# A change to a kernel

A Trainium2 kernel in raw Bass. Each change is traced through the code before it is run; then its result is given, and at the end why.

## The inputs

From the reference program:

~~~python
D_MODEL = 1024
BATCH = 1
SEQ = 256
DEPTH = 1
DEC_BATCH = 1
DEC_SEQ = 64
PAST_LEN = 256
CHUNK = 64
EPS = 1e-6
MLSTM_HEADS = 4
MLSTM_HEAD_DIM = D_MODEL // MLSTM_HEADS
MLSTM_WIDTH = MLSTM_HEADS * MLSTM_HEAD_DIM
CONV_W = 4
GMLP_GROUPS = 4
GMLP_WIDTH = D_MODEL
GMLP_GROUP_DIM = GMLP_WIDTH // GMLP_GROUPS
GMLP_CHUNK = 128
N_MEM = 256
MEM_HEADS = 4
MEM_HEAD_DIM = D_MODEL // MEM_HEADS
MEM_WIDTH = MEM_HEADS * MEM_HEAD_DIM
N_BRANCH = 3
N_GROUPS = 4
EXPERTS_PER_GROUP = 8
N_EXPERTS = N_GROUPS * EXPERTS_PER_GROUP
TOP_K = 2
D_EXPERT = 256
IN_COLS = 4 * MLSTM_WIDTH + 2 * MLSTM_HEADS + 2 * GMLP_WIDTH + MEM_WIDTH + N_BRANCH * D_MODEL
kernel_name = "hybrid_mlstm_gmlp_memattn_hmoe_step"
~~~

The reference program's inputs, by name, type and shape:

~~~text
x_prompt: float32 [1, 256, 1024]
x_sample: float32 [1, 64, 1024]
mem_prompt: float32 [1, 256, 1024]
cache_mem_k: float32 [1, 1, 256, 4, 256]
cache_mem_v: float32 [1, 1, 256, 4, 256]
state_mlstm_C: float32 [1, 1, 4, 256, 256]
state_mlstm_n: float32 [1, 1, 4, 256]
state_mlstm_m: float32 [1, 1, 4]
state_mlstm_conv: float32 [1, 1, 3, 2048]
norm_mix_g: float32 [1, 1024]
w_in: float32 [1, 1024, 10248]
mlstm_i_b: float32 [1, 4]
mlstm_f_b: float32 [1, 4]
mlstm_conv_w: float32 [1, 4, 2048]
mlstm_conv_b: float32 [1, 2048]
mlstm_norm_g: float32 [1, 1024]
gmlp_norm_g: float32 [1, 1024]
gmlp_norm_b: float32 [1, 1024]
gmlp_w_s: float32 [1, 4, 128, 128]
gmlp_b_s: float32 [1, 4, 128]
mem_norm_g: float32 [1, 1024]
w_mem_k: float32 [1, 1024, 1024]
w_mem_v: float32 [1, 1024, 1024]
w_br_mlstm: float32 [1, 1024, 1024]
w_br_gmlp: float32 [1, 1024, 1024]
w_br_mem: float32 [1, 1024, 1024]
w_out: float32 [1, 1024, 1024]
norm_moe_g: float32 [1, 1024]
w_router_group: float32 [1, 1024, 4]
b_router_group: float32 [1, 4]
w_router_expert: float32 [1, 1024, 32]
b_router_expert: float32 [1, 32]
w_exp_gate: float32 [1, 32, 1024, 256]
w_exp_up: float32 [1, 32, 1024, 256]
w_exp_down: float32 [1, 32, 256, 1024]
norm_final_g: float32 [1024]
~~~

## The kernel

This version passes the check below. Parts that the changes do not touch are left out, as marked.

~~~python
import numpy as np
from contextlib import ExitStack
import concourse.bass as bass
from concourse import mybir
FP32 = mybir.dt.float32
FP32R = mybir.dt.float32r
I32 = mybir.dt.int32
U32 = mybir.dt.uint32
ALU = mybir.AluOpType
ACT = mybir.ActivationFunctionType
AX = mybir.AxisListType
D = 1024
KC = D // 128
TP, TS = 256, 64
T = TP + TS
TILES = [(0, 128), (128, 128), (256, 64)]
H, HD = 4, 256
CW = 4
NMEM = 256
G, EPG, DE = 4, 8, 256
E = G * EPG
GW = EPG + 2
EPS = 1e-6
QSCALE = HD ** -0.5
RING = 2
UW = 2048
RAWW = (CW - 1) + TP + (CW - 1) + TS
SRAW = CW - 1 + TP
CONVW = RAWW - (CW - 1)
WTW = TP + 128 + TS
SLOTS = 128
LEVELS = -(-T // SLOTS)
NS = 8
STREAM = []
# ... lines 35 to 39 left out
NU = len(STREAM)
AT = {what: u for u, what in enumerate(STREAM)}
ROWS_AT = {5: 1, 9: 2, 17: 3}
WEIGHTS_AT = {0: 0, 7: 1, 11: 2, 19: 3}
ROUND_AT = {1: 0, 5: 1, 6: 2, 8: 3, 10: 4}
REST_AT = {1: 0, 5: 1, 10: 4}
NO_ROW = 512
ROOT_SEED = 1597463007.0
QK0, V0, O0, I0, F0, U0, GV0, MQ0, GATE0 = 0, 2048, 3072, 4096, 4100, 4104, 5128, 6152, 7176
LOGITS_AT = {(2, 0): (0, 1), (3, 0): (2, 3), (3, 2): (4,)}
RES_ORDER = ((0, 1, 2), (0, 1, 2), (0, 1, 2), (2, 0, 1))
P_MIX, P_MEM, P_MOE, P_HN, P_CW, P_CB, P_ALL = 0, 8, 16, 24, 32, 96, 112
def make_steps():
    units, steps = [], []
    def step(kind, *args, ring="ms", eng="D", **kw):
        steps.append(dict(kind=kind, args=args, ring=ring, eng=eng, **kw))
    def unit(*what):
        units.append(what)
        return len(units) - 1
    step("gains")
    for i in range(2):
        for half in range(2):
# ... lines 62 to 118 left out
    def event():
        if events:
            f, h = events.pop(0)
            f(h)
# ... lines 123 to 127 left out
    def branch_out(b, w, ev=lambda: None):
        for u in range(4):
            ng = unit("w_in", GATE0 + b * D + u * 256)
            nb = unit(w, u * 256)
            for c in (2 * u, 2 * u + 1):
                step("gate", b, c, ring="pj", eng="A", unit=ng, last=c % 2 == 1)
            for c in (2 * u, 2 * u + 1):
                step("br", b, c, ring="pj", eng="D", unit=nb, last=c % 2 == 1)
                ev()
# ... lines 137 to 173 left out
STEPS, UNITS = make_steps()
NBANK = {"pj": 4, "ms": 4, "hx": 3}
# ... lines 176 to 186 left out
def build_kernel(nc, ins, outs):
    I, O = ins, outs
    ctx = ExitStack()
    with ctx:
        def sb(name, shape, dt=FP32):
            return ctx.enter_context(nc.sbuf_tensor(name, shape, dt))
        def sem(name):
            return ctx.enter_context(nc.semaphore(name))
        place = [0]
        ARENA = 48544
        ARENA_AT = 229344 - 4 * ARENA
        arena = nc.alloc_sbuf_tensor_at("arena", [128, ARENA], FP32, offset=ARENA_AT, align_bytes=32)
        def rounded(name, off, *dims):
            return nc.alloc_sbuf_tensor_at(name, [128, *dims], FP32R, offset=ARENA_AT + 4 * off, align_bytes=32)
        def at(off, *dims):
            n = int(np.prod(dims))
            assert off + n <= ARENA, (off, n)
            v = arena[:, off:off + n]
            if len(dims) == 2:
                v = v.rearrange("p (a b) -> p a b", b=dims[1])
            elif len(dims) == 3:
                v = v.rearrange("p (a b c) -> p a b c", b=dims[1], c=dims[2])
            elif len(dims) == 4:
                v = v.rearrange("p (a b c d) -> p a b c d", b=dims[1], c=dims[2], d=dims[3])
            return v
        def region(n):
            place[0] += n
            return place[0] - n
        x_tm = at(region(3 * D), 3, D)
        XN0 = region(2 * KC * T)
        xn_r = rounded("xn_r", XN0, 2, KC, T)
        XS = region(3 * D)
        xs_tm = at(XS, 3, D)
        h_tm = at(XS, 3, D)
        R_IG, R_F, R_AB, R_EX, R_LF, R_BC, R_A, R_M, R_MM = range(9)
# ... lines 222 to 240 left out
        def take(*dims):
            v = at(off[0], *dims)
            off[0] += int(np.prod(dims))
            return v
# ... lines 245 to 250 left out
        B0 = place[0]
# ... lines 252 to 281 left out
        SLOT_AT = (BR0, XN0, Q0, Q0 + 2 * UW, RING0, SP0, SP0 + 2 * UW, B0 + 2 * UW)
# ... lines 283 to 289 left out
        squares = x_tm
        xg = [rounded(f"xg{k}", B0 + k * 2 * KC * SLOTS, KC, 2, SLOTS) for k in range(2)]
        og = rounded("og", B0 + 2 * KC * G * SLOTS, 3, G, SLOTS)
        off[0] = B0 + 2 * KC * G * SLOTS + 3 * G * SLOTS
        pone_r = rounded("pone_r", off[0], 2, 3, G * GW)
        take(2, 3, G * GW)
        weights = take(3, G * GW)
# ... lines 297 to 316 left out
        before = sb("before", [128, 128])
# ... lines 318 to 351 left out
        cnt = sb("cnt", [1, 8])
        comb = sb("comb", [128, G, GW])
        more = sb("more", [1, 1], I32)
        tokf = sb("tokf", [128, 3, 2])
        tokid = sb("tokid", [128, 3, 2], FP32R)
        slot_token = sb("slot_token", [128, G], U32)
        slot_out = sb("slot_out", [128, G], U32)
        gpk = sb("gpk", [128, KC])
        spread_rows = nc.dram_tensor("gate_rows", (H, T + TS + 1), FP32, kind="Internal").ap()
        x_rows = nc.dram_tensor("x_rows", (T, D), FP32, kind="Internal").ap()
        pj = ctx.enter_context(nc.psum_tensor("pj", [128, 4, 512], FP32))
        ms = ctx.enter_context(nc.psum_tensor("ms", [128, 4, 512], FP32))
        BANKS = {"pj": pj, "ms": ms, "hx": ms}
# ... lines 365 to 373 left out
        ready = {"pj": sem("pj_ready"), "ms": sem("ms_ready"), "hx": sem("hx_ready")}
        freed = {(r, e): sem(f"{r}_evacuated_{e}") for r in ("pj", "ms", "hx") for e in "AD"}
# ... lines 376 to 397 left out
        s_nfg, s_gpk = sem("nf_g_loaded"), sem("moe_gain_loaded")
        s_lgx, s_lge, s_route, s_pone = sem("router_arg"), sem("router_exp"), sem("routed"), sem("expert_weights_split")
        s_tokid, s_rows = sem("token_numbers"), sem("x_rows_written")
        s_logits, s_lgT, s_more = sem("logits_summed"), sem("logits_scaled"), sem("levels_counted")
# ... lines 402 to 408 left out
        m_hi, m_lo, m_used = sem("unit_high"), sem("unit_rest"), sem("unit_used")
        m_onehot, m_slot, m_index = sem("token_onehots"), sem("slot_tokens_summed"), sem("slot_tokens_copied")
        m_row, m_rowT, m_xgh, m_xgl = [sem(f"slot_rows_loaded{k}") for k in range(G)], sem("slot_rows_T"), sem("slot_x_high"), sem("slot_x_rest")
        m_comb, m_combined = sem("slot_weights_summed"), sem("slot_weights_copied")
        m_outrow = sem("slot_output_rows_ready")
# ... lines 414 to 422 left out
        NPJ, NMS = len(_ring_steps["pj"]), len(_ring_steps["ms"])
        def done(*name):
            s = _by_name[name]
            return freed[s["ring"], s["eng"]], s["evacuated"]
        def until(engine, semaphore, value):
            if not isinstance(value, int) or value > 0:
                engine.wait_ge(semaphore, value)
        def loaded(lv, u):
            return m_full[u % NS], 32 * (u // NS + 1) + 32 * len(range(u % NS, NU, NS)) * lv
        def bank_of(s):
            return BANKS[s["ring"]][:, s["at"] % NBANK[s["ring"]], :]
# ... lines 434 to 515 left out
        def _(pe):
            mm, tr = nc.tensor.matmul, nc.tensor.transpose
            def project(s, out_rows, out_cols, pairs):
                for k, (l, r) in enumerate(pairs):
                    last = mm(bank_of(s)[0:out_rows, 0:out_cols], l, r, start=k == 0, stop=k == len(pairs) - 1)
                return last
            def keep_busy(count):
                for _ in range(count):
                    mm(pj[:, 1, 0:128], ident[:, :], ident[:, :], start=True, stop=True)
            PARTS = ((0, 0), (0, 1), (1, 0))
            def project_samples(s, x_s, w):
                for k in range(KC):
                    for q in range(2):
                        last = mm(bank_of(s)[:, 0:256], x_s[:, k, :, :], w[:, q, k, :], start=k + q == 0, stop=k == KC - 1 and q == 1)
                return last
            def project_parts(s, out_rows, out_cols, pairs):
                return project(s, out_rows, out_cols, [pairs(k, p, q) for k in range(KC) for p, q in PARTS])
            for s in STEPS:
# ... lines 534 to 743 left out
                    for i in range(3):
                        last = mm(b[:, 0:G], ones128[:, :], ohg[:, i, :], start=i == 0, stop=i == 2)
                last.then_inc(ready[s["ring"]], 1)
                if kind == "totals":
                    keep_busy(2)
            def slot_tokens(lv):
                until(pe, m_xgl, 2 * G * lv)
                if isinstance(lv, int):
                    pe.wait_ge(s_tokid, 1)
                for g in range(G):
                    pe.wait_ge(m_onehot, G * lv + g + 1)
                    b = pj[:, 0, :] if g else ms[:, 3, :]
                    for i in range(3):
                        last = mm(b[:, 2 * g:2 * g + 2], og[:, i, g, :], tokid[:, i, :], start=i == 0, stop=i == 2)
                    if g in (0, G - 1):
                        last.then_inc(m_slot, 1)
            def slot_rows_T(lv, g):
                if g == 0:
                    until(pe, m_yadd, 2 * G * lv)
                else:
                    pe.wait_ge(m_xgl, 2 * (G * lv + g))
                if g == 1:
                    for e in "AD":
                        pe.wait_ge(freed["hx", e], _seen["hx", e])
                if g >= 2:
                    pe.wait_ge(m_combined, 2 * (G * lv + g))
                pe.wait_ge(m_row[g], 16 * lv + 16)
                banks = pj if g == 0 else ms
                cols_of = xrow[:, g % 3, :].rearrange("s (p k) -> s k p", k=KC)
                for half in range(2):
                    for k in range(4):
                        last = tr(banks[:, 2 + half, k * 128:(k + 1) * 128], cols_of[:, 4 * half + k, :], ident[:, :])
                    last.then_inc(m_rowT, 1)
            def slot_weights(lv, g):
                if g == 0:
                    pe.wait_ge(s_pone, 1)
                    until(pe, m_htl, E * lv)
                else:
                    pe.wait_ge(m_xgl, 2 * (G * lv + g) + 2)
                out = ms[:, 2 if g else 0, 0:2 * GW].rearrange("s (q e) -> s q e", q=2)
                for i in range(3):
                    last = mm(out, og[:, i, g, :], pone_r[:, :, i, g * GW:(g + 1) * GW], start=i == 0, stop=i == 2)
                last.then_inc(m_comb, 1)
            def gate_up(lv, x, part):
                u, g = AT[x, part], x // EPG
                k0 = 0
                if part == "A":
                    until(pe, m_hid, E * lv + x - 1)
                else:
                    k0 = 4
                if x == 0 and part == "A":
                    pe.wait_ge(m_index, 2 * lv + 2)
                    pe.wait_ge(m_outrow, 2 * lv + 2)
                pe.wait_ge(m_lo, NU * lv + u + 1)
                w = w_r[u % NS].rearrange("p a (h k n) -> p a k h n", h=2, n=DE)
                order = [(k, xp, wp) for k in range(4) for xp, wp in PARTS]
                if x % EPG == 0:
                    order = [(k, 0, wp) for k in range(4) for wp in range(2)] + [(k, 1, 0) for k in range(4)]
                for j, (k, xp, wp) in enumerate(order):
                    if x % EPG == 0 and j < 8 and wp == 0:
                        pe.wait_ge(m_xgh, KC * (G * lv + g) + k0 + k + 1)
                    if x % EPG == 0 and j == 8:
                        pe.wait_ge(m_xgl, 2 * (G * lv + g) + (1 if part == "A" else 2))
                    last = mm(pj[:, x % 2, :].rearrange("p (h n) -> p h n", h=2), xg[g % 2][:, k0 + k, xp, :], w[:, wp, k, :, :],
                              start=k0 + j == 0, stop=k0 == 4 and j == 11)
                last.then_inc(m_used, 1)
            def hidden_T(lv, x):
                pe.wait_ge(m_hid, E * lv + x + 1)
                until(pe, m_htl, E * lv + x - 1)
                if x == 0:
                    pe.wait_ge(m_combined, 2 * G * lv + 2)
                for c in range(2):
                    last = tr(ms[:, x % 2, c * 128:c * 128 + 128], hid[:, x % 2, c * 128:c * 128 + 128], ident[:, :])
                last.then_inc(m_ht, 1)
            def down(lv, x):
                u, e = AT[x, "D"], x % EPG
                pe.wait_ge(m_lo, NU * lv + u + 1)
                if x < E - 1:
                    pe.wait_ge(m_htl, E * lv + x + 1)
                else:
                    pe.wait_ge(m_hth, E * lv + x + 1)
                if e == 0:
                    until(pe, m_yadd, 2 * (G * lv + x // EPG))
                for half in range(2):
                    order = [(c, xp, wp) for c in range(2) for xp, wp in PARTS]
                    if x == E - 1:
                        order = [(c, 0, wp) for c in range(2) for wp in range(2)] + [(c, 1, 0) for c in range(2)]
                    for j, (c, xp, wp) in enumerate(order):
                        if x == E - 1 and half == 0 and j == 4:
                            pe.wait_ge(m_htl, E * lv + x + 1)
                        last = mm(pj[:, 2 + half, :], hidT[:, x % 2, xp, c, :], w_r[u % NS][:, wp, c * D + half * 512:c * D + half * 512 + 512],
                                  start=e == 0 and j == 0, stop=e == EPG - 1 and j == 5)
                    if half == 0 and e == EPG - 1:
                        last.then_inc(m_yhalf, 1)
                last.then_inc(m_used, 1)
            def level(lv):
                slot_tokens(lv)
                if isinstance(lv, int):
                    keep_busy(9)
                slot_rows_T(lv, 0)
                for x in range(E):
                    g, e = x // EPG, x % EPG
                    gate_up(lv, x, "A")
                    if x in WEIGHTS_AT:
                        slot_weights(lv, WEIGHTS_AT[x])
                    if x:
                        hidden_T(lv, x - 1)
                    gate_up(lv, x, "B")
                    if x:
                        down(lv, x - 1)
                    if x in ROWS_AT:
                        slot_rows_T(lv, ROWS_AT[x])
                hidden_T(lv, E - 1)
                down(lv, E - 1)
# ... lines 858 to 867 left out
        def _(act):
            af = nc.scalar.activation
            chained = [0]
            def link(ins):
                chained[0] += 1
                ins.then_inc(achain, 1)
                act.wait_ge(achain, chained[0])
# ... lines 875 to 878 left out
            act.dma_start(srows[0:48, :], I["state_mlstm_conv"][0, 0].rearrange("j (c p) -> (j c) p", p=128)).then_inc(s_srows, 16)
            act.dma_start(gpk[:, :], I["norm_moe_g"][0, :].rearrange("(p k) -> p k", k=KC)).then_inc(s_gpk, 16)
            act.dma_start(srows[48:56, :], I["state_mlstm_n"][0, 0].rearrange("h (c p) -> (h c) p", p=128)).then_inc(s_srows, 16)
            act.wait_ge(s_init, 1)
            af(sd[:, 23:24], var[:, 23:24], ACT.Sqrt)
            def unit_first_part(n):
                act.wait_ge(unit_full[n % RING], 16 * (n // RING + 1))
                if n >= RING:
                    act.wait_ge(ready["pj"], _last_use[n - RING] + 1)
                af(unit_r[n % RING][:, 0, :], ringw[:, n % RING, :], ACT.Copy).then_inc(u_hi, 1)
            def first_unit_high(half, signal):
                cs = slice(half * (UW // 2), half * (UW // 2) + UW // 2)
                af(unit_r[0][:, 0, cs], ringw[:, 0, cs], ACT.Copy).then_inc(signal, 1)
            def memory_squares(i):
                af(xs_tm[:, i, :], mem_tm[:, i, :], ACT.Square, accum_out=ssx[:, 3 + i:4 + i]).then_inc(s_ss, 1)
            def unit_high(lv, u):
                act.wait_ge(*loaded(lv, u))
                af(w_r[u % NS][:, 0, :], raw_w[u % NS], ACT.Copy).then_inc(m_hi, 1)
            def sample_gelu(u):
                act.wait_ge(*done("gv", u, 2))
                g_ = gv_tm[0:TS, 2, u * 256:u * 256 + 256]
                af(g_, g_, ACT.Gelu_apprx_tanh).then_inc(s_gelu, 1)
            def silu(c):
                act.wait_ge(s_conv, c + 1)
                af(qkT[:, c, 0:TP], cvb[:, c % 2, 0:TP], ACT.Silu)
                af(qkT[:, c, TP:T], cvb[:, c % 2, SRAW:SRAW + TS], ACT.Silu).then_inc(s_silu, 1)
            for s in STEPS:
# ... lines 906 to 917 left out
                elif kind == "xnorm":
                    act.wait_ge(s_x, 48)
                    for i, (t0, n) in enumerate(TILES):
                        af(xs_tm[0:n, i, :], x_tm[0:n, i, :], ACT.Square, accum_out=ssx[0:n, i:i + 1]).then_inc(s_ss, 1)
                    act.wait_ge(s_var, 2)
                    af(sd[:, 0:3], var[:, 0:3], ACT.Sqrt).then_inc(s_sd, 1)
# ... lines 924 to 1080 left out
                elif kind == "res":
# ... lines 1082 to 1092 left out
                    act.wait_ge(s_ss, 5 + k)
                    af(junk[0:n, :], x_tm[0:n, i, u * 256:(u + 1) * 256], ACT.Square, accum_out=sq[0:n, i, u:u + 1]).then_inc(s_ss, 1)
                elif kind == "hnT" and a[0] % 2 == 0:
                    c, = a
                    af(hnT[:, c, :], b[:, 0:T], ACT.Copy, scale=prT[:, P_MOE + c:P_MOE + c + 1]).then_inc(free, 1)
                elif kind == "moe_var":
                    act.wait_ge(s_var, 5)
                    af(sd[:, 20:23], var[:, 20:23], ACT.Sqrt).then_inc(s_sd, 1)
                elif kind == "lgt":
                    unit_high(0, 5)
                    unit_high(0, 6)
                    act.wait_ge(s_lgx, 1)
                    af(expo.rearrange("p a b -> p (a b)"), expo.rearrange("p a b -> p (a b)"), ACT.Exp).then_inc(s_lge, 1)
                    unit_high(0, 7)
                    af(sd[:, 23:24], var[:, 23:24], ACT.Silu)
                if kind == "unit_split":
                    unit_first_part(a[0] + RING)
                elif s["ring"] == "pj" and kind != "qk" and s["last"] and s["unit"] + RING < len(UNITS):
                    unit_first_part(s["unit"] + RING)
            def slot_x_high(lv, g):
                if g >= 2:
                    act.wait_ge(m_used, NU * lv + AT[EPG * (g - 1) - 1, "B"] + 1)
                if g == 0 and isinstance(lv, int):
                    act.wait_ge(s_gpk, 16)
                banks = pj if g == 0 else ms
                for half in range(2):
                    act.wait_ge(m_rowT, 2 * (G * lv + g) + half + 1)
                    for j in range(4):
                        k = 4 * half + j
                        af(xg[g % 2][:, k, 0, :], banks[:, 2 + half, j * SLOTS:(j + 1) * SLOTS], ACT.Copy, scale=gpk[:, k:k + 1]).then_inc(m_xgh, 1)
            def silu_gate(lv, x):
                act.wait_ge(m_used, NU * lv + AT[x, "B"] + 1)
                until(act, m_hid, E * lv + x - 1)
                if x % EPG == 0:
                    act.wait_ge(m_combined, 2 * (G * lv + x // EPG) + 2)
                af(sgh[:, x % 2, :], pj[:, x % 2, 0:DE], ACT.Silu, scale=comb[:, x // EPG, EPG:EPG + 1]).then_inc(m_silu, 1)
            def hidden_high(lv, x):
                act.wait_ge(m_ht, E * lv + x + 1)
                if x >= 2:
                    act.wait_ge(m_used, NU * lv + AT[x - 2, "D"] + 1)
                af(hidT[:, x % 2, 0, :, :].rearrange("p a b -> p (a b)"), ms[:, x % 2, 0:DE], ACT.Copy).then_inc(m_hth, 1)
            def group_squares(lv, g):
                if isinstance(lv, int):
                    act.wait_ge(s_rows, 48)
                for half in range(2):
                    act.wait_ge(m_yadd, 2 * (G * lv + g) + half + 1)
                    af(squares[:, g % 3, half * 512:half * 512 + 512], xrow[:, g % 3, half * 512:half * 512 + 512], ACT.Square, scale=D ** -0.5, accum_out=ssx[:, 2 * g + half:2 * g + half + 1]).then_inc(m_gss, 1)
            def group_deviation(lv, g):
                act.wait_ge(m_gvar, lv + 1)
                af(sd[:, g:g + 1], var[:, g:g + 1], ACT.Sqrt).then_inc(m_gsd, 1)
            def level(lv):
                slot_x_high(lv, 0)
                if not isinstance(lv, int):
                    unit_high(lv, 4)
                for x in range(1, E + 1):
                    g, e = x // EPG, x % EPG
                    silu_gate(lv, x - 1)
                    if x == E:
                        if isinstance(lv, int):
                            act.wait_ge(s_sd, 5)
                        af(sd[:, 23:24], var[:, 23:24], ACT.Sqrt)
                    if x + 1 < E and (x > 1 or not isinstance(lv, int)):
                        unit_high(lv, AT[x + 1, "A"])
                    if g and e == 2:
                        group_squares(lv, g - 1)
                    if x - 1 in ROWS_AT:
                        slot_x_high(lv, ROWS_AT[x - 1])
                    hidden_high(lv, x - 1)
                    if x + 1 < E and (x > 1 or not isinstance(lv, int)):
                        unit_high(lv, AT[x + 1, "B"])
                    if x < E and (x > 1 or not isinstance(lv, int)):
                        unit_high(lv, AT[x, "D"])
                group_squares(lv, G - 1)
                group_deviation(lv, G - 1)
                act.wait_ge(m_grs, 4 * lv + 4)
                act.wait_ge(m_ygain, lv + 1)
                y_ = xrow[:, (G - 1) % 3, 0:512]
                af(y_, y_, ACT.Copy, scale=rs[:, G - 1:G]).then_inc(m_yfin, 1)
            level(0)
            need = act.value_load(more[0:1, 0:1], min_val=0, max_val=LEVELS - 1)
# ... lines 1173 to 1179 left out
        def _(dve):
            v = nc.vector
            chained = [0]
            def link(ins):
                chained[0] += 1
                ins.then_inc(dchain, 1)
                dve.wait_ge(dchain, chained[0])
            def refine(k, c0, c1, signal=None):
                dve.wait_ge(s_sd, k)
                link(v.reciprocal(rs[:, c0:c1], sd[:, c0:c1]))
                link(v.tensor_tensor(nt[:, c0:c1], rs[:, c0:c1], rs[:, c0:c1], ALU.mult))
                link(v.tensor_tensor(nt[:, c0:c1], nt[:, c0:c1], var[:, c0:c1], ALU.mult))
                link(v.tensor_scalar(nt[:, c0:c1], nt[:, c0:c1], -0.5, 1.5, ALU.mult, ALU.add))
                last = v.tensor_tensor(rs[:, c0:c1], rs[:, c0:c1], nt[:, c0:c1], ALU.mult)
                if signal is None:
                    link(last)
                else:
                    last.then_inc(signal, 1)
            def last_variance(lv):
                g = G - 1
                dve.wait_ge(m_gss, 2 * (G * lv + g) + 2)
                v.tensor_scalar(var[:, g:g + 1], ssx[:, 2 * g:2 * g + 1], ssx[:, 2 * g + 1:2 * g + 2], EPS, ALU.add, ALU.add).then_inc(m_gvar, 1)
                dve.wait_ge(m_gvar, lv + 1)
                v.tensor_scalar(var[:, G + g:G + g + 1], var[:, g:g + 1], -0.5, None, ALU.mult).then_inc(m_grs, 1)
            def last_scale(lv):
                g = G - 1
                r, q = rs[:, g:g + 1], nt[:, g:g + 1]
                dve.wait_ge(m_gsd, lv + 1)
                v.reciprocal(r, sd[:, g:g + 1]).then_inc(m_grs, 1)
                dve.wait_ge(m_grs, 4 * lv + 2)
                v.scalar_tensor_tensor(q, r, var[:, G + g:G + g + 1], r, ALU.mult, ALU.mult).then_inc(m_grs, 1)
                dve.wait_ge(m_grs, 4 * lv + 3)
                v.scalar_tensor_tensor(r, q, 1.5, r, ALU.add, ALU.mult).then_inc(m_grs, 1)
                dve.wait_ge(m_grs, 4 * lv + 4)
# ... lines 1214 to 1217 left out
            dve.wait_ge(s_init, 1)
            def token_onehots(g0, g1):
                for g in range(g0, g1):
                    v.tensor_tensor(og[:, :, g, :], slotno[:, :].unsqueeze(1).to_broadcast([128, 3, SLOTS]),
                                    key[:, :, g:g + 1].to_broadcast([128, 3, SLOTS]), ALU.is_equal).then_inc(m_onehot, 1)
            def slot_index(lv, k):
                dve.wait_ge(m_slot, 2 * lv + k + 1)
                if k == 0:
                    v.tensor_copy(slot_token[:, 0:1], ms[:, 3, 0:1]).then_inc(m_index, 1)
                else:
                    v.tensor_copy(slot_token[:, 1:G], pj[:, 0, 0:2 * G].rearrange("p (g a) -> p g a", a=2)[:, 1:G, 0]).then_inc(m_index, 1)
            def output_rows():
                v.tensor_scalar(slot_out[:, 0:1], ms[:, 3, 1:2], float(NO_ROW), None, ALU.add).then_inc(m_outrow, 1)
                v.tensor_scalar(slot_out[:, 1:G], pj[:, 0, 0:2 * G].rearrange("p (g a) -> p g a", a=2)[:, 1:G, 1], float(NO_ROW), None, ALU.add).then_inc(m_outrow, 1)
            def slot_x_rest(lv, g):
                if g == 0 and isinstance(lv, int):
                    dve.wait_ge(s_gpk, 16)
                banks = pj if g == 0 else ms
                for half in range(2):
                    dve.wait_ge(m_xgh, KC * (G * lv + g) + 4 * half + 4)
                    for j in range(4):
                        k = 4 * half + j
                        ins = v.scalar_tensor_tensor(xg[g % 2][:, k, 1, :], banks[:, 2 + half, j * SLOTS:(j + 1) * SLOTS], gpk[:, k:k + 1], xg[g % 2][:, k, 0, :],
                                                     ALU.mult, ALU.subtract)
                    ins.then_inc(m_xgl, 1)
            def unit_second_part(n):
                dve.wait_ge(u_hi, n + 1)
                v.tensor_tensor(unit_r[n % RING][:, 1, :], ringw[:, n % RING, :], unit_r[n % RING][:, 0, :], ALU.subtract).then_inc(u_lo, 1)
            def rest(dst, x, high, count, value, signal):
                dve.wait_ge(count, value)
                v.tensor_tensor(dst, x, high, ALU.subtract).then_inc(signal, 1)
            def unit_rest(lv, u):
                dve.wait_ge(m_hi, NU * lv + u + 1)
                v.tensor_tensor(w_r[u % NS][:, 1, :], raw_w[u % NS], w_r[u % NS][:, 0, :], ALU.subtract).then_inc(m_lo, 1)
            def conv(c):
                dve.wait_ge(*done("qk", c))
                link(v.tensor_copy(raw[:, c % 4, SRAW:SRAW + CW - 1], stT[:, 0:48].rearrange("p (j c) -> p c j", c=16)[:, c, :]))
                r, o = raw[:, c % 4, :], cvb[:, c % 2, :]
                for j in range(CW - 1):
                    ins = v.scalar_tensor_tensor(o, r[:, j:j + CONVW], prT[:, P_CW + 16 * j + c:P_CW + 16 * j + c + 1], o, ALU.mult, ALU.add)
                    if j < CW - 2:
                        link(ins)
                ins.then_inc(s_conv, 1)
            def heads_rest(i):
                t0, n = TILES[i]
                rest(br_r[:, 1, :, t0:t0 + n], oT[:, :, t0:t0 + n], br_r[:, 0, :, t0:t0 + n], s_hTh, i + 1, s_hTl)
            for s in STEPS:
# ... lines 1265 to 1518 left out
                elif kind == "logits" and a[0] == 0:
                    v.memset(lg[64:128, 2, :], 0.0)
                    link(v.memset(cand, 0.5))
                    dve.wait_ge(s_const, 2)
                    v.tensor_copy(tokid[:, :, :], tokf[:, :, :]).then_inc(s_tokid, 1)
                elif kind == "lgt":
                    dve.wait_ge(s_logits, 1)
# ... lines 1526 to 1535 left out
                elif kind == "ranks":
                    ins = v.scalar_tensor_tensor(key, b[:, 0:3 * G].rearrange("p (i g) -> p i g", g=G), 1.0, ohg, ALU.add, ALU.mult)
                    ins.then_inc(free, 1)
                    dve.wait_ge(*done("ranks"))
                    token_onehots(0, 2)
                    slot_index(0, 0)
                    token_onehots(2, G)
                    v.tensor_tensor(expo[:, :, 0:G], lg[:, :, 0:G], gmax[:, :, 0:1].to_broadcast([128, 3, G]), ALU.subtract)
                    dve.wait_ge(s_route, 1)
                    for i in range(3):
# ... lines 1546 to 1549 left out
                        ins = v.max(emax[:, i, :], elog[:, i, :])
                    link(ins)
                    v.tensor_tensor(expo[:, :, G:G + 1], emax[:, :, 1:2], emax[:, :, 0:1], ALU.subtract).then_inc(s_lgx, 1)
                    slot_index(0, 1)
                    output_rows()
                elif kind == "totals":
                    link(v.tensor_reduce(cnt[:, 0:1], b[0:1, 0:G], axis=AX.X, op=ALU.max))
                    v.tensor_copy(cnt[:, 3:4], cnt[:, 0:1]).then_inc(free, 1)
                    link(v.tensor_scalar(cnt[:, 1:2], cnt[:, 0:1], SLOTS + 0.5, None, ALU.is_ge))
                    for lv in range(2, LEVELS):
                        link(v.tensor_scalar(cnt[:, 2:3], cnt[:, 0:1], lv * SLOTS + 0.5, None, ALU.is_ge))
                        link(v.tensor_tensor(cnt[:, 1:2], cnt[:, 1:2], cnt[:, 2:3], ALU.add))
                    v.tensor_copy(more[:, :], cnt[:, 1:2]).then_inc(s_more, 1)
                    for i in range(3):
                        ins = v.max_index(eidx[:, i, :], emax[:, i, :], elog[:, i, :])
                    link(ins)
# ... lines 1566 to 1585 left out
                    link(ins)
                    link(v.tensor_copy(pone_r[:, 0, :, :], weights))
                    v.tensor_tensor(pone_r[:, 1, :, :], weights, pone_r[:, 0, :, :], ALU.subtract).then_inc(s_pone, 1)
                if kind == "unit_split":
                    unit_second_part(a[0] + RING)
                elif s["ring"] == "pj" and kind != "qk" and s["last"] and s["unit"] + RING < len(UNITS):
                    unit_second_part(s["unit"] + RING)
            def group_weights(lv, g):
                dve.wait_ge(m_comb, G * lv + g + 1)
                b = ms[:, 2 if g else 0, :]
                v.tensor_copy(comb[:, g, :], b[:, 0:GW]).then_inc(m_combined, 1)
                dve.wait_ge(m_combined, 2 * (G * lv + g) + 1)
                v.tensor_tensor(comb[:, g, :], comb[:, g, :], b[:, GW:2 * GW], ALU.add).then_inc(m_combined, 1)
            def hidden(lv, x):
                if x % EPG == 0:
                    dve.wait_ge(m_combined, 2 * (G * lv + x // EPG) + 2)
                dve.wait_ge(m_silu, E * lv + x + 1)
                until(dve, m_ht, E * lv + x - 1)
                v.scalar_tensor_tensor(hid[:, x % 2, :], pj[:, x % 2, DE:2 * DE], comb[:, x // EPG, x % EPG:x % EPG + 1], sgh[:, x % 2, :], ALU.mult, ALU.mult).then_inc(m_hid, 1)
            def hidden_rest(lv, x):
                dve.wait_ge(m_hth, E * lv + x + 1)
                v.tensor_tensor(hidT[:, x % 2, 1, :, :].rearrange("p a b -> p (a b)"), ms[:, x % 2, 0:DE], hidT[:, x % 2, 0, :, :].rearrange("p a b -> p (a b)"),
                                ALU.subtract).then_inc(m_htl, 1)
            def y_add(lv, g, half):
                if half == 0:
                    dve.wait_ge(m_yhalf, G * lv + g + 1)
                else:
                    dve.wait_ge(m_used, NU * lv + AT[EPG * g + EPG - 1, "D"] + 1)
                x_ = xrow[:, g % 3, half * 512:half * 512 + 512]
                v.tensor_tensor(x_, x_, pj[:, 2 + half, :], ALU.add).then_inc(m_yadd, 1)
            def level(lv):
                slot_x_rest(lv, 0)
                for u in (range(5, 6) if isinstance(lv, int) else range(2, 5)):
                    unit_rest(lv, u)
                group_weights(lv, 0)
                for x in range(1, E + 1):
                    g, e = x // EPG, x % EPG
                    hidden(lv, x - 1)
                    if x > 1 and x - 1 in WEIGHTS_AT:
                        group_weights(lv, WEIGHTS_AT[x - 1])
                    if g and e == 1:
                        y_add(lv, g - 1, 0)
                        y_add(lv, g - 1, 1)
                    elif g and e == 5:
                        dve.wait_ge(m_gfactor, (G - 1) * lv + g)
                        if g == 1 and isinstance(lv, int):
                            dve.wait_ge(s_nfg, 16)
                        y_ = xrow[:, (g - 1) % 3, :]
                        v.scalar_tensor_tensor(y_, y_, rs[:, g - 1:g], nf_g[:, :], ALU.mult, ALU.mult).then_inc(m_yfin, 1)
                    if x + 1 < E and (x > 1 or not isinstance(lv, int)):
                        unit_rest(lv, AT[x + 1, "A"])
                    if x - 1 in ROWS_AT:
                        slot_x_rest(lv, ROWS_AT[x - 1])
                    hidden_rest(lv, x - 1)
                    if x + 1 < E:
                        unit_rest(lv, AT[x + 1, "B"])
                    if x < E:
                        unit_rest(lv, AT[x, "D"])
                y_add(lv, G - 1, 0)
                y_add(lv, G - 1, 1)
                y_ = xrow[:, (G - 1) % 3, :]
                dve.wait_ge(m_gss, 2 * (G * lv + G - 1) + 1)
                v.tensor_tensor(y_[:, 0:512], y_[:, 0:512], nf_g[:, 0:512], ALU.mult).then_inc(m_ygain, 1)
                last_variance(lv)
                last_scale(lv)
                v.scalar_tensor_tensor(y_[:, 512:D], y_[:, 512:D], rs[:, G - 1:G], nf_g[:, 512:D], ALU.mult, ALU.mult).then_inc(m_yfin, 1)
            level(0)
            dve.wait_ge(s_more, 1)
            need = dve.value_load(more[0:1, 0:1], min_val=0, max_val=LEVELS - 1)
            with dve.If(need >= 1):
                with dve.Fori(1, LEVELS) as lv:
                    with dve.If(need >= lv):
                        for k in range(G):
                            dve.wait_ge(m_yout[k], 16 * lv)
                        v.tensor_scalar(key, key, -float(SLOTS), None, ALU.add).then_inc(t_key, 1)
                        dve.wait_ge(t_key, lv)
                        token_onehots(0, G)
# ... lines 1663 to 1669 left out
        def _(pool):
            g = nc.gpsimd
            pchain = ctx.enter_context(nc.semaphore("pool_chain"))
            chained = [0]
            def link(ins):
                chained[0] += 1
                ins.then_inc(pchain, 1)
                pool.wait_ge(pchain, chained[0])
# ... lines 1678 to 1688 left out
            def pair_samples(dst, x_r):
                for part in range(2):
                    g.tensor_copy(dst[:, :, part, :], x_r[:, part, :, TP:T]).then_inc(s_pair, 1)
            def load_cache_k(h):
                pool.dma_start(cmk[:, h % 2, :, :], I["cache_mem_k"][0, 0, :, h, :].rearrange("(j p) d -> p j d", p=128)).then_inc(s_cachek[h % 2], 16)
            def load_cache_v(h):
                pool.dma_start(cmv[:, h % 2, :, :], I["cache_mem_v"][0, 0, :, h, :].rearrange("(j p) d -> p j d", p=128)).then_inc(s_cachev[h % 2], 16)
            def load_state(h):
                pool.dma_start(C0[:, h % 2, :, 0:HD], I["state_mlstm_C"][0, 0, h].rearrange("(k p) e -> p k e", p=128)).then_inc(s_c0[h % 2], 16)
# ... lines 1698 to 1786 left out
            def gather_rows(lv, k):
                if k < 2:
                    pool.wait_ge(m_index, 2 * lv + k + 1)
                elif k == 3:
                    pool.wait_ge(m_yout[0], 16 * lv + 16)
                pool.indirect_dma_start(xrow[:, k % 3, :], None, x_rows, bass.IndirectOffsetOnAxis(slot_token[:, k:k + 1], 0)).then_inc(m_row[k], 16)
            def rows_out(lv, k):
                pool.wait_ge(m_yfin, (G + 1) * lv + k + (2 if k == G - 1 else 1))
                pool.indirect_dma_start(O["y_rows"], bass.IndirectOffsetOnAxis(slot_out[:, k:k + 1], 0), xrow[:, k % 3, :], None,
                                        bounds_check=T - 1, oob_is_err=False).then_inc(m_yout[k], 16)
# ... lines 1797 to 1810 left out
            def level(lv):
                for k in range(3):
                    gather_rows(lv, k)
                pool.wait_ge(m_outrow, 2 * lv + 2)
                group_factor(lv, 0)
                rows_out(lv, 0)
                gather_rows(lv, 3)
                for k in range(1, G - 1):
                    group_factor(lv, k)
                    rows_out(lv, k)
# ... lines 1821 to 1832 left out
INS = ["x_prompt", "x_sample", "mem_prompt", "cache_mem_k", "cache_mem_v", "state_mlstm_C", "state_mlstm_n", "state_mlstm_m", "state_mlstm_conv",
# ... lines 1834 to 1836 left out
OUTS = [("y_rows", (T, D)), ("mem_k_prompt", (1, 1, NMEM, H, HD)), ("mem_v_prompt", (1, 1, NMEM, H, HD)),
# ... lines 1838 to 1840 left out
def kernel(**inputs):
# ... lines 1842 to 1844 left out
    arrays, ins, outs = {}, {}, {}
    for name in INS:
        a = np.ascontiguousarray(inputs[name])
        arrays["in_" + name] = a
        ins[name] = nc.dram_tensor("in_" + name, a.shape, mybir.dt.from_np(a.dtype), kind="ExternalInput").ap()
    for name, shape in OUTS:
        outs[name] = nc.dram_tensor("out_" + name, shape, FP32, kind="ExternalOutput").ap()
# ... lines 1852 to 1856 left out
~~~

## The check

Each version is built for the chip and then run in the instruction-level simulator with its race detector on. The run must end, and the outputs must be finite and agree with the reference within bounds. A version can fail by a data race, a semaphore race, a deadlock, NaN or inf, wrong values, a read of memory that it has not written, or a refusal by the build. The simulator fills memory that was never written with NaN and refuses most reads of bytes that still belong to an earlier tile.

## Change 1, to the kernel above

~~~diff
--- before.py
+++ after.py
@@ -744,12 +744,8 @@
                     for i in range(3):
                         last = mm(b[:, 0:G], ones128[:, :], ohg[:, i, :], start=i == 0, stop=i == 2)
                 last.then_inc(ready[s["ring"]], 1)
-                if kind == "totals":
-                    keep_busy(2)
             def slot_tokens(lv):
-                until(pe, m_xgl, 2 * G * lv)
-                if isinstance(lv, int):
-                    pe.wait_ge(s_tokid, 1)
+                pe.wait_ge(m_xgl, 2 * G * lv)
                 for g in range(G):
                     pe.wait_ge(m_onehot, G * lv + g + 1)
                     b = pj[:, 0, :] if g else ms[:, 3, :]
@@ -757,6 +753,19 @@
                         last = mm(b[:, 2 * g:2 * g + 2], og[:, i, g, :], tokid[:, i, :], start=i == 0, stop=i == 2)
                     if g in (0, G - 1):
                         last.then_inc(m_slot, 1)
+            def first_tokens(g0, g1):
+                for g in range(g0, g1):
+                    for i in range(3):
+                        last = mm(ms[:, 3, 2 * g:2 * g + 2], og[:, i, g, :], tokid[:, i, :], start=i == 0, stop=i == 2)
+                last.then_inc(m_slot, 1)
+            def first_rows_T():
+                pe.wait_ge(m_onehot, 1)
+                for half in range(2):
+                    for k in range(4):
+                        for i, (t0, n) in enumerate(TILES):
+                            cols_of = x_tm[0:n, i, :].rearrange("t (p k) -> t k p", k=KC)
+                            last = mm(pj[:, 2 + half, k * 128:(k + 1) * 128], cols_of[:, 4 * half + k, :], og[0:n, i, 0, :].bitcast(FP32), start=i == 0, stop=i == 2)
+                    last.then_inc(m_rowT, 1)
             def slot_rows_T(lv, g):
                 if g == 0:
                     until(pe, m_yadd, 2 * G * lv)
@@ -765,6 +774,7 @@
                 if g == 1:
                     for e in "AD":
                         pe.wait_ge(freed["hx", e], _seen["hx", e])
+                    pe.wait_ge(m_outrow, 2 * lv + 2)
                 if g >= 2:
                     pe.wait_ge(m_combined, 2 * (G * lv + g))
                 pe.wait_ge(m_row[g], 16 * lv + 16)
@@ -791,7 +801,7 @@
                     until(pe, m_hid, E * lv + x - 1)
                 else:
                     k0 = 4
-                if x == 0 and part == "A":
+                if x == 0 and part == "A" and not isinstance(lv, int):
                     pe.wait_ge(m_index, 2 * lv + 2)
                     pe.wait_ge(m_outrow, 2 * lv + 2)
                 pe.wait_ge(m_lo, NU * lv + u + 1)
@@ -837,18 +847,25 @@
                         last.then_inc(m_yhalf, 1)
                 last.then_inc(m_used, 1)
             def level(lv):
-                slot_tokens(lv)
                 if isinstance(lv, int):
-                    keep_busy(9)
-                slot_rows_T(lv, 0)
+                    first_rows_T()
+                else:
+                    slot_tokens(lv)
+                    slot_rows_T(lv, 0)
                 for x in range(E):
                     g, e = x // EPG, x % EPG
                     gate_up(lv, x, "A")
                     if x in WEIGHTS_AT:
                         slot_weights(lv, WEIGHTS_AT[x])
+                    if x == 0 and isinstance(lv, int):
+                        pe.wait_ge(s_tokid, 1)
+                        pe.wait_ge(m_onehot, G)
+                        first_tokens(0, 2)
                     if x:
                         hidden_T(lv, x - 1)
                     gate_up(lv, x, "B")
+                    if x == 0 and isinstance(lv, int):
+                        first_tokens(2, G)
                     if x:
                         down(lv, x - 1)
                     if x in ROWS_AT:
@@ -889,6 +906,12 @@
             def first_unit_high(half, signal):
                 cs = slice(half * (UW // 2), half * (UW // 2) + UW // 2)
                 af(unit_r[0][:, 0, cs], ringw[:, 0, cs], ACT.Copy).then_inc(signal, 1)
+            def slot_x_high(lv, g, half):
+                banks = pj if g == 0 else ms
+                act.wait_ge(m_rowT, 2 * (G * lv + g) + half + 1)
+                for j in range(4):
+                    k = 4 * half + j
+                    af(xg[g % 2][:, k, 0, :], banks[:, 2 + half, j * SLOTS:(j + 1) * SLOTS], ACT.Copy, scale=gpk[:, k:k + 1]).then_inc(m_xgh, 1)
             def memory_squares(i):
                 af(xs_tm[:, i, :], mem_tm[:, i, :], ACT.Square, accum_out=ssx[:, 3 + i:4 + i]).then_inc(s_ss, 1)
             def unit_high(lv, u):
@@ -1100,26 +1123,18 @@
                     af(sd[:, 20:23], var[:, 20:23], ACT.Sqrt).then_inc(s_sd, 1)
                 elif kind == "lgt":
                     unit_high(0, 5)
-                    unit_high(0, 6)
+                    act.wait_ge(s_gpk, 16)
+                    slot_x_high(0, 0, 0)
                     act.wait_ge(s_lgx, 1)
                     af(expo.rearrange("p a b -> p (a b)"), expo.rearrange("p a b -> p (a b)"), ACT.Exp).then_inc(s_lge, 1)
+                    slot_x_high(0, 0, 1)
+                    unit_high(0, 6)
                     unit_high(0, 7)
                     af(sd[:, 23:24], var[:, 23:24], ACT.Silu)
                 if kind == "unit_split":
                     unit_first_part(a[0] + RING)
                 elif s["ring"] == "pj" and kind != "qk" and s["last"] and s["unit"] + RING < len(UNITS):
                     unit_first_part(s["unit"] + RING)
-            def slot_x_high(lv, g):
-                if g >= 2:
-                    act.wait_ge(m_used, NU * lv + AT[EPG * (g - 1) - 1, "B"] + 1)
-                if g == 0 and isinstance(lv, int):
-                    act.wait_ge(s_gpk, 16)
-                banks = pj if g == 0 else ms
-                for half in range(2):
-                    act.wait_ge(m_rowT, 2 * (G * lv + g) + half + 1)
-                    for j in range(4):
-                        k = 4 * half + j
-                        af(xg[g % 2][:, k, 0, :], banks[:, 2 + half, j * SLOTS:(j + 1) * SLOTS], ACT.Copy, scale=gpk[:, k:k + 1]).then_inc(m_xgh, 1)
             def silu_gate(lv, x):
                 act.wait_ge(m_used, NU * lv + AT[x, "B"] + 1)
                 until(act, m_hid, E * lv + x - 1)
@@ -1141,8 +1156,9 @@
                 act.wait_ge(m_gvar, lv + 1)
                 af(sd[:, g:g + 1], var[:, g:g + 1], ACT.Sqrt).then_inc(m_gsd, 1)
             def level(lv):
-                slot_x_high(lv, 0)
                 if not isinstance(lv, int):
+                    for half in range(2):
+                        slot_x_high(lv, 0, half)
                     unit_high(lv, 4)
                 for x in range(1, E + 1):
                     g, e = x // EPG, x % EPG
@@ -1156,7 +1172,11 @@
                     if g and e == 2:
                         group_squares(lv, g - 1)
                     if x - 1 in ROWS_AT:
-                        slot_x_high(lv, ROWS_AT[x - 1])
+                        g_next = ROWS_AT[x - 1]
+                        if g_next >= 2:
+                            act.wait_ge(m_used, NU * lv + AT[EPG * (g_next - 1) - 1, "B"] + 1)
+                        for half in range(2):
+                            slot_x_high(lv, g_next, half)
                     hidden_high(lv, x - 1)
                     if x + 1 < E and (x > 1 or not isinstance(lv, int)):
                         unit_high(lv, AT[x + 1, "B"])
@@ -1220,6 +1240,11 @@
                 for g in range(g0, g1):
                     v.tensor_tensor(og[:, :, g, :], slotno[:, :].unsqueeze(1).to_broadcast([128, 3, SLOTS]),
                                     key[:, :, g:g + 1].to_broadcast([128, 3, SLOTS]), ALU.is_equal).then_inc(m_onehot, 1)
+            def first_index():
+                dve.wait_ge(m_slot, 2)
+                b = ms[:, 3, 0:2 * G].rearrange("p (g a) -> p g a", a=2)
+                v.tensor_copy(slot_token[:, :], b[:, :, 0]).then_inc(m_index, 2)
+                v.tensor_scalar(slot_out[:, :], b[:, :, 1], float(NO_ROW), None, ALU.add).then_inc(m_outrow, 2)
             def slot_index(lv, k):
                 dve.wait_ge(m_slot, 2 * lv + k + 1)
                 if k == 0:
@@ -1229,17 +1254,14 @@
             def output_rows():
                 v.tensor_scalar(slot_out[:, 0:1], ms[:, 3, 1:2], float(NO_ROW), None, ALU.add).then_inc(m_outrow, 1)
                 v.tensor_scalar(slot_out[:, 1:G], pj[:, 0, 0:2 * G].rearrange("p (g a) -> p g a", a=2)[:, 1:G, 1], float(NO_ROW), None, ALU.add).then_inc(m_outrow, 1)
-            def slot_x_rest(lv, g):
-                if g == 0 and isinstance(lv, int):
-                    dve.wait_ge(s_gpk, 16)
+            def slot_x_rest(lv, g, half):
                 banks = pj if g == 0 else ms
-                for half in range(2):
-                    dve.wait_ge(m_xgh, KC * (G * lv + g) + 4 * half + 4)
-                    for j in range(4):
-                        k = 4 * half + j
-                        ins = v.scalar_tensor_tensor(xg[g % 2][:, k, 1, :], banks[:, 2 + half, j * SLOTS:(j + 1) * SLOTS], gpk[:, k:k + 1], xg[g % 2][:, k, 0, :],
-                                                     ALU.mult, ALU.subtract)
-                    ins.then_inc(m_xgl, 1)
+                dve.wait_ge(m_xgh, KC * (G * lv + g) + 4 * half + 4)
+                for j in range(4):
+                    k = 4 * half + j
+                    ins = v.scalar_tensor_tensor(xg[g % 2][:, k, 1, :], banks[:, 2 + half, j * SLOTS:(j + 1) * SLOTS], gpk[:, k:k + 1], xg[g % 2][:, k, 0, :],
+                                                 ALU.mult, ALU.subtract)
+                ins.then_inc(m_xgl, 1)
             def unit_second_part(n):
                 dve.wait_ge(u_hi, n + 1)
                 v.tensor_tensor(unit_r[n % RING][:, 1, :], ringw[:, n % RING, :], unit_r[n % RING][:, 0, :], ALU.subtract).then_inc(u_lo, 1)
@@ -1537,9 +1559,7 @@
                     ins = v.scalar_tensor_tensor(key, b[:, 0:3 * G].rearrange("p (i g) -> p i g", g=G), 1.0, ohg, ALU.add, ALU.mult)
                     ins.then_inc(free, 1)
                     dve.wait_ge(*done("ranks"))
-                    token_onehots(0, 2)
-                    slot_index(0, 0)
-                    token_onehots(2, G)
+                    token_onehots(0, G)
                     v.tensor_tensor(expo[:, :, 0:G], lg[:, :, 0:G], gmax[:, :, 0:1].to_broadcast([128, 3, G]), ALU.subtract)
                     dve.wait_ge(s_route, 1)
                     for i in range(3):
@@ -1550,16 +1570,11 @@
                         ins = v.max(emax[:, i, :], elog[:, i, :])
                     link(ins)
                     v.tensor_tensor(expo[:, :, G:G + 1], emax[:, :, 1:2], emax[:, :, 0:1], ALU.subtract).then_inc(s_lgx, 1)
-                    slot_index(0, 1)
-                    output_rows()
+                    dve.wait_ge(s_gpk, 16)
+                    slot_x_rest(0, 0, 0)
                 elif kind == "totals":
                     link(v.tensor_reduce(cnt[:, 0:1], b[0:1, 0:G], axis=AX.X, op=ALU.max))
                     v.tensor_copy(cnt[:, 3:4], cnt[:, 0:1]).then_inc(free, 1)
-                    link(v.tensor_scalar(cnt[:, 1:2], cnt[:, 0:1], SLOTS + 0.5, None, ALU.is_ge))
-                    for lv in range(2, LEVELS):
-                        link(v.tensor_scalar(cnt[:, 2:3], cnt[:, 0:1], lv * SLOTS + 0.5, None, ALU.is_ge))
-                        link(v.tensor_tensor(cnt[:, 1:2], cnt[:, 1:2], cnt[:, 2:3], ALU.add))
-                    v.tensor_copy(more[:, :], cnt[:, 1:2]).then_inc(s_more, 1)
                     for i in range(3):
                         ins = v.max_index(eidx[:, i, :], emax[:, i, :], elog[:, i, :])
                     link(ins)
@@ -1586,6 +1601,12 @@
                     link(ins)
                     link(v.tensor_copy(pone_r[:, 0, :, :], weights))
                     v.tensor_tensor(pone_r[:, 1, :, :], weights, pone_r[:, 0, :, :], ALU.subtract).then_inc(s_pone, 1)
+                    slot_x_rest(0, 0, 1)
+                    link(v.tensor_scalar(cnt[:, 1:2], cnt[:, 0:1], SLOTS + 0.5, None, ALU.is_ge))
+                    for lv in range(2, LEVELS):
+                        link(v.tensor_scalar(cnt[:, 2:3], cnt[:, 0:1], lv * SLOTS + 0.5, None, ALU.is_ge))
+                        link(v.tensor_tensor(cnt[:, 1:2], cnt[:, 1:2], cnt[:, 2:3], ALU.add))
+                    v.tensor_copy(more[:, :], cnt[:, 1:2]).then_inc(s_more, 1)
                 if kind == "unit_split":
                     unit_second_part(a[0] + RING)
                 elif s["ring"] == "pj" and kind != "qk" and s["last"] and s["unit"] + RING < len(UNITS):
@@ -1609,18 +1630,24 @@
             def y_add(lv, g, half):
                 if half == 0:
                     dve.wait_ge(m_yhalf, G * lv + g + 1)
+                    if g == 0 and isinstance(lv, int):
+                        dve.wait_ge(m_row[0], 16)
                 else:
                     dve.wait_ge(m_used, NU * lv + AT[EPG * g + EPG - 1, "D"] + 1)
                 x_ = xrow[:, g % 3, half * 512:half * 512 + 512]
                 v.tensor_tensor(x_, x_, pj[:, 2 + half, :], ALU.add).then_inc(m_yadd, 1)
             def level(lv):
-                slot_x_rest(lv, 0)
+                if not isinstance(lv, int):
+                    for half in range(2):
+                        slot_x_rest(lv, 0, half)
                 for u in (range(5, 6) if isinstance(lv, int) else range(2, 5)):
                     unit_rest(lv, u)
                 group_weights(lv, 0)
                 for x in range(1, E + 1):
                     g, e = x // EPG, x % EPG
                     hidden(lv, x - 1)
+                    if x == 1 and isinstance(lv, int):
+                        first_index()
                     if x > 1 and x - 1 in WEIGHTS_AT:
                         group_weights(lv, WEIGHTS_AT[x - 1])
                     if g and e == 1:
@@ -1635,7 +1662,8 @@
                     if x + 1 < E and (x > 1 or not isinstance(lv, int)):
                         unit_rest(lv, AT[x + 1, "A"])
                     if x - 1 in ROWS_AT:
-                        slot_x_rest(lv, ROWS_AT[x - 1])
+                        for half in range(2):
+                            slot_x_rest(lv, ROWS_AT[x - 1], half)
                     hidden_rest(lv, x - 1)
                     if x + 1 < E:
                         unit_rest(lv, AT[x + 1, "B"])
~~~

### Trace

1. The hunks, in order.
- PE: `keep_busy(2)` goes; `slot_tokens` serves only register levels and waits `m_xgl`.
- PE: new `first_tokens` (all groups into `ms[:, 3, 0:8]`, `m_slot`) and `first_rows_T` (`x_tm` times `og[.., 0, :].bitcast(FP32)` into `pj` banks 2 and 3, `m_onehot`, `m_rowT`).
- PE: `slot_rows_T` for g == 1 waits `m_outrow >= 2*lv+2`; `gate_up(0, 0, "A")` loses its `m_index` and `m_outrow` waits.
- PE `level(0)`: `first_rows_T`, then `first_tokens(0, 2)` after `slot_weights`, `first_tokens(2, G)` after `gate_up(0, 0, "B")`; `keep_busy(9)` goes.
- ACT: `slot_x_high` is split by half; group 0 of level 0 moves into "lgt".
- DVE: new `first_index`; `slot_x_rest` is split by half; half 0 moves into "ranks", half 1 into "totals", followed by the `more` computation; `y_add(0, 0, 0)` waits `m_row[0]`.

2. Semaphore counts at level 0. `m_rowT` gets 2 from `first_rows_T`, as it did from `slot_rows_T(0, 0)`. `m_slot` gets 1 + 1 = 2, so level 1 still waits 3 and 4. `m_index` and `m_outrow` each get one increment of 2, total 2. `m_xgh` gets 8 per group and `m_xgl` 2 per group. All totals are unchanged. Pool's `gather_rows(0, 0)` waits `m_index >= 1`, a value that the +2 increment jumps over; only that one increment can meet it, so the wait is unambiguous.

3. Can the new order deadlock? PE ends its steps with the "totals" matmul `mm(b[:, 0:G], ones128, ohg ...)`, then runs `first_rows_T`, which needs `m_onehot >= 1` from DVE's "ranks". DVE's "ranks" increments `free` first, so a PE wait on the ranks bank is met. DVE then does `token_onehots(0, G)`, increments `s_lgx`, and waits `m_xgh >= 4`. ACT in "lgt" waits `m_rowT >= 1` (PE, above) and gives `m_xgh` 4. It then waits `s_lgx`, already given, does Exp, and then half 1 with `m_rowT >= 2`. DVE's "totals" gives `s_pone` and then waits `m_xgh >= 8`, which ACT supplies. PE `gate_up(0, 0, "A")` needs `m_xgl >= 1`; `slot_weights` needs `s_pone`; part B needs `m_xgl >= 2`. DVE `first_index` needs `m_slot >= 2`, given after part B, which needs only `m_lo` of earlier units and `m_xgl`. The ordering of steps in `make_steps` is left out; the printed waits form no cycle.

4. `pj` banks 2 and 3 in `first_rows_T`. Each k block is a group with `start=i == 0`, finished at i == 2 before the next opens. The Trainium skill, PSUM — Partial Sum Buffer, states that a first matmul clears the written-bits of the bank, not the data, so finished blocks keep their values. Tile 2 uses `x_tm[0:64, 2, :]` and `og[0:64, ...]`, so unwritten rows 64 to 127 are not read. The stationary column (p, k) matches `gpk`'s `(p k)` layout. Empty slots give zero columns, which are finite. ACT reads bank 2 after `m_rowT >= 1` while PE writes bank 3. DVE reads bank 2 after `m_xgh >= 4`, when ACT has left it. Bank 3 follows the same pattern with 2 and 8. `down(0, 0)` rewrites both banks after part B's `m_xgl >= 2` wait, which closes that reuse.

5. Operand legality. Both operands of the new matmul are FP32 views in SBUF, output 128 columns of PSUM. `og` is written as FP32R and holds 0 and 1, so the bitcast reads exact values. The Trainium skill does not say whether the build refuses such a view; this stays a small open risk.

6. `x_tm` read by PE. Its last writers are the "res" steps, upstream of the router and so of `m_onehot`. The next writer is `squares = x_tm` in `group_squares(0, 0)`, behind `m_yadd`, behind `m_yhalf` from later matmuls. Matmuls complete in program order, so the read is finished first.

7. `xg[0]` written earlier. `xg[0]` sits at `B0`, 2048 words; `og` starts at `B0 + 4096`; `xg[1]` lies between. ACT writes it behind `m_rowT >= 1`, hence behind PE's completion of every step matmul and behind `m_onehot`. Which earlier tenants occupy `B0` is left out. Any reader upstream of the router is ordered by that chain.

8. `ms` bank 3. Does `first_tokens(0, 2)` overwrite a live step bank? It follows `slot_weights(0, 0)`'s `s_pone` wait, and DVE increments `s_pone` after linking its `tensor_reduce` of the totals bank and evacuating ranks. So both are read first. The four groups use disjoint columns 0:2 to 6:8, each closed before the next opens. DVE reads only after `m_slot >= 2`, so no PE write overlaps. `slot_rows_T(0, 1)` rewrites banks 2 and 3 of `ms` behind the added `pe.wait_ge(m_outrow, 2 * lv + 2)`. That increment sits on the `tensor_scalar`; the preceding `tensor_copy` of the same bank signals `m_index`, which PE no longer waits on at level 0. It does wait `m_row[1] >= 16`, whose gather waited `m_index >= 2`, and that orders the copy explicitly.

9. Waits removed from `gate_up(0, 0, "A")`. They protected `pj` bank 0, which held slot tokens; at level 0 nothing writes tokens there now. Earlier "pj" ring users of banks 0 and 1 were evacuated upstream of the router, hence before `m_onehot`. `ms` bank 0 in `slot_weights` keeps its `s_pone` wait, and `og` group 0 is covered by `m_onehot >= 1`.

10. `xrow[:, 0, :]`. PE no longer waits `m_row[0]` at level 0, so DVE's first use needs its own order: `dve.wait_ge(m_row[0], 16)` in `y_add(0, 0, 0)` supplies it, and half 1 follows on the same queue. The gathers now start later, after `first_index`, which only adds order against `x_rows` and the earlier tenant of `xrow`. `slot_rows_T(0, 1)` at x = 5 needs `m_row[1]`; `first_index` runs at x = 1, so it arrives. Pool's `m_outrow >= 2` still precedes `rows_out`.

11. Neighbours on DVE. `cnt[:, 0:1]` was linked long before the moved `is_ge` chain, and each link in it survives. `slot_x_high` on ACT and `slot_x_rest` on DVE each read `gpk` behind `s_gpk >= 16`. ACT's `value_load(more ...)` comes after all of level 0, whose `m_combined` waits follow DVE's later instructions; no printed line has ACT wait `s_more`, and in both versions the write precedes DVE's `level(0)`. ACT's `m_used` wait for g_next >= 2 is carried over with the same value: g_next = 2 gives `AT[7, "B"] + 1`.

12. Register levels. `slot_tokens(1)` waits `m_xgl >= 8`; `slot_x_high(1, 0, half)` waits `m_rowT` 9 and 10; `slot_rows_T(1, 1)` waits `m_outrow >= 4`, already required at x = 0. The sequence equals the old one.

13. Weighing. No printed line shows a certain fault. The riskiest new access is PE's rewrite of `ms` bank 3 after `first_index`, closed by `pe.wait_ge(m_outrow, 2 * lv + 2)` with `m_row[1]`; next is the earlier write of `xg[0]`, closed by the `m_rowT` wait as far as printed. The remaining risks, in order, are a build refusal of the bitcast operand and an unseen overlap at `B0`. The forecast is a pass.

Verdict before the run: it passes the check (chance of passing: 70 in 100).

### Result

The version passed the check. It also gave the right result on a Trainium2 chip.

## Why change 1 passed

A near version read memory that it had not written, or went out of bounds:

~~~text
RuntimeError: Attempt to read data for sbuf tensor arena_49 (id: 6) accessed memory that's potentially conflicting with
  - og_71 (line 200, 
~~~

From that version to this one:

~~~diff
--- before.py
+++ after.py
@@ -291,5 +291,4 @@
         xg = [rounded(f"xg{k}", B0 + k * 2 * KC * SLOTS, KC, 2, SLOTS) for k in range(2)]
         og = rounded("og", B0 + 2 * KC * G * SLOTS, 3, G, SLOTS)
-        og_full = at(B0 + 2 * KC * G * SLOTS, 3, G, SLOTS)
         off[0] = B0 + 2 * KC * G * SLOTS + 3 * G * SLOTS
         pone_r = rounded("pone_r", off[0], 2, 3, G * GW)
@@ -766,5 +765,5 @@
                         for i, (t0, n) in enumerate(TILES):
                             cols_of = x_tm[0:n, i, :].rearrange("t (p k) -> t k p", k=KC)
-                            last = mm(pj[:, 2 + half, k * 128:(k + 1) * 128], cols_of[:, 4 * half + k, :], og_full[0:n, i, 0, :], start=i == 0, stop=i == 2)
+                            last = mm(pj[:, 2 + half, k * 128:(k + 1) * 128], cols_of[:, 4 * half + k, :], og[0:n, i, 0, :].bitcast(FP32), start=i == 0, stop=i == 2)
                     last.then_inc(m_rowT, 1)
             def slot_rows_T(lv, g):
@@ -1242,9 +1241,9 @@
                     v.tensor_tensor(og[:, :, g, :], slotno[:, :].unsqueeze(1).to_broadcast([128, 3, SLOTS]),
                                     key[:, :, g:g + 1].to_broadcast([128, 3, SLOTS]), ALU.is_equal).then_inc(m_onehot, 1)
-            def first_index(k):
-                dve.wait_ge(m_slot, k + 1)
-                b = ms[:, 3, 4 * k:4 * k + 4].rearrange("p (g a) -> p g a", a=2)
-                v.tensor_copy(slot_token[:, 2 * k:2 * k + 2], b[:, :, 0]).then_inc(m_index, 1)
-                v.tensor_scalar(slot_out[:, 2 * k:2 * k + 2], b[:, :, 1], float(NO_ROW), None, ALU.add).then_inc(m_outrow, 1)
+            def first_index():
+                dve.wait_ge(m_slot, 2)
+                b = ms[:, 3, 0:2 * G].rearrange("p (g a) -> p g a", a=2)
+                v.tensor_copy(slot_token[:, :], b[:, :, 0]).then_inc(m_index, 2)
+                v.tensor_scalar(slot_out[:, :], b[:, :, 1], float(NO_ROW), None, ALU.add).then_inc(m_outrow, 2)
             def slot_index(lv, k):
                 dve.wait_ge(m_slot, 2 * lv + k + 1)
@@ -1649,6 +1648,5 @@
                     hidden(lv, x - 1)
                     if x == 1 and isinstance(lv, int):
-                        first_index(0)
-                        first_index(1)
+                        first_index()
                     if x > 1 and x - 1 in WEIGHTS_AT:
                         group_weights(lv, WEIGHTS_AT[x - 1])
~~~

The weakest place was the new moving operand in `first_rows_T`, which needs the one-hots as FP32 although they are stored as FP32R. `token_onehots` writes them under the name `og`, a separate tensor that `rounded` allocates over bytes of `arena`. The passing line reads `og[0:n, i, 0, :].bitcast(FP32)`. This is the same tensor under another dtype, behind `pe.wait_ge(m_onehot, 1)`, which covers group 0.

The near version read `og_full[0:n, i, 0, :]`, with `og_full = at(B0 + 2 * KC * G * SLOTS, 3, G, SLOTS)`. `at` returns a slice of `arena`, so the read went through `arena` to bytes last written as `og`. The message names that pair of tensors, `arena_49` against `og_71`. It does not name the instruction. The diff removes the definition of `og_full` and its one use, which is this matmul. The other differing lines, in `first_index`, read `ms` in PSUM and do not touch `arena` or `og`.

The rule comes from the check and the message: bytes belong to the tensor that last wrote them, and most reads under another name are refused. The addresses and the `m_onehot` wait are the same in both versions, so the near read would likely return the right bytes on a chip (not run). The version with the bitcast gave the right result on a chip.

The trace in hindsight. The forecast was right. Step 5 touched the deciding operand but treated it only as a risk of build refusal. It did not note that `.bitcast(FP32)` keeps the writer's name `og`, and step 13 ranked `ms` bank 3 as the riskiest access. The result settles both the bitcast doubt and the doubt about `B0`.

Step 7 is false in "`og` starts at `B0 + 4096`". The offset is 2 × 8 × 4 × 128 = 8192 words. `xg[1]` covers only `B0 + 2048` to `B0 + 4096`. No overlap follows. Step 3 is false in saying that part B "needs only `m_lo` of earlier units and `m_xgl`": `gate_up(0, 0, "B")` waits `m_lo` for its own unit and also `m_xgh` from 5 to 8. ACT's `slot_x_high(0, 0, 1)` supplies those `m_xgh` counts, so that wait adds no cycle.

Steps 3, 6, 7 and 9 rested on left-out lines: step order, the "res" writers and earlier tenants.

To carry over. When a change reads a tensor allocated over an arena under another dtype, check that the read goes through the handle that wrote the bytes, as a bitcast of `og` does. An `at(...)` view of the arena at the same offset is a different tensor to the simulator.
